# A change to a kernel

A Trainium2 kernel in raw Bass. Each change is traced through the code before it is run; then its result is given, and at the end why.

## The inputs

From the reference program:

~~~python
D_MODEL = 2048
BATCH = 1
SEQ = 256
DEPTH = 1
HEAD_DIM = 64
N_HEADS_SWA = 16
N_KV_SWA = 2
N_HEADS_FOX = 16
WINDOW = 128
BLOCK = 128
D_FF = 5632
CONV_WIDTH = 3
EPS = 1e-6
D_SWA = N_HEADS_SWA * HEAD_DIM
D_KV_SWA = N_KV_SWA * HEAD_DIM
D_FOX = N_HEADS_FOX * HEAD_DIM
D_MIX = D_SWA + D_FOX
D_IN = D_SWA + 2 * D_KV_SWA + 3 * D_FOX + N_HEADS_FOX
CTX_LEN = 256
GRID_W = 64
N_Q_HEADS = D_MODEL // (2 * HEAD_DIM)
N_KV_HEADS = N_Q_HEADS // 4
ATTN_WIDTH = N_Q_HEADS * HEAD_DIM
KV_WIDTH = N_KV_HEADS * HEAD_DIM
POOL_WINDOWS = (2, 4, 8, 16)
POOL_GROUPS = len(POOL_WINDOWS)
POOL_WIDTH = D_MODEL - ATTN_WIDTH
POOL_GROUP_DIM = POOL_WIDTH // POOL_GROUPS
MIX_WIDTH = ATTN_WIDTH + POOL_WIDTH
IN_WIDTH = ATTN_WIDTH + 2 * KV_WIDTH + POOL_WIDTH
D_FF_2 = 4 * D_MODEL
ROPE_BASE = 10000.0
N_MOD = 6
NEG_INF = -1e30
_drawn_inputs = setup_inputs
def setup_inputs(seed=0):
    out = dict(first_inputs(seed))
    for name, value in second_inputs(seed + 1).items():
        if name != "x":
            out[name + "_2"] = value
    return out
def setup_inputs(seed=0):
    import zlib
    import numpy as np
    out = dict(_drawn_inputs(seed))
    spreads = {}
    factors = {'conv_b': 3.515,
     'ctx_2': 6.005,
     'norm_attn_w_2': 8.0,
     'norm_mlp_w_2': 8.0,
     'b_ada_2': 2.928,
     'attn_sink_2': 8.0,
     'pool_scale_2': 4.858,
     'final_norm_w_2': 2.91}
    for name, (base, spread) in spreads.items():
        noise = np.random.default_rng([zlib.crc32(name.encode()), seed]).standard_normal(out[name].shape)
        drawn = base * np.exp(spread * noise) if base else spread * noise
        out[name] = __import__('jax').numpy.asarray(drawn.astype(out[name].dtype))
    for name, factor in factors.items():
        out[name] = (out[name] * factor).astype(out[name].dtype)
    return out
~~~

## The kernel

This version passes the check below. Parts that the changes do not touch are left out, as marked.

~~~python
from contextlib import ExitStack
import numpy as np
import concourse.bass as bass
from concourse import mybir
F32 = mybir.dt.float32
F32R = mybir.dt.float32r
ALU = mybir.AluOpType
ACT = mybir.ActivationFunctionType
AX_X = mybir.AxisListType.X
P = 128
TOK = 256
NB = TOK // P
D = 2048
KT = D // P
# ... lines 15 to 17 left out
N = 512
# ... lines 19 to 32 left out
FF2 = 8192
GROUPS2 = 4
WINDOWS = (2, 4, 8, 16)
# ... lines 36 to 42 stand in the diff
NEG = -1e30
C_ID, C_QS, C_TRI, C_ONE, C_ALI, C_CAU, C_MASK, C_COS, C_SIN, C_END = 0, 128, 136, 264, 392, 776, 1160, 2184, 2312, 2440
SLOPES = 2.0 ** (-8.0 * np.arange(1, HEADS + 1) / HEADS)
PV = DH + 1
BIG = 3e38
PHASES = [("in1", 9, 4), ("out1", 4, 4), ("up1a", 8, 4), ("down1a", 4, 4), ("up1b", 8, 4), ("down1b", 4, 4),
          ("up1c", 6, 4), ("down1c", 4, 3), ("in2", 5, 4), ("out2", 4, 4), ("mlp2", 32, 4)]
FIRST_LOAD, FIRST_EVAC = {}, {}
_l = _e = 0
for _name, _n, _per in PHASES:
    FIRST_LOAD[_name], FIRST_EVAC[_name] = _l, _e
# ... lines 54 to 58 left out
def constants():
# ... lines 60 to 83 left out
    for g, w in enumerate(WINDOWS):
        lo, hi = np.clip(q - w // 2, 0, TOK), np.clip(q - w // 2 + w, 0, TOK)
        pool[:, g, :] = ((s >= lo) & (s < hi)) / (hi - lo).astype(np.float32) - (s == q)
    return t, np.ascontiguousarray(pool.reshape(NB, P, len(WINDOWS) * TOK).transpose(1, 0, 2))
def build(nc, a):
    ctx = ExitStack()
# ... lines 90 to 95 left out
    KB_ = 1024
# ... lines 97 to 120 left out
    h_hi = place("h_hi", [P, KT, TOK], "h", dt=F32R)
    h_lo = place("h_lo", [P, KT, TOK], "h", 16 * KB_, F32R)
# ... lines 123 to 162 left out
    cx = p2[:, :, N:]
    final_row = place("final_row", [P, D], "ada")
    junk = place("junk", [P, N], "tmp", 8 * KB_)
    stage = place("stage", [P, 7, P], "y", 4 * KB_)
    consts = small("consts", [P, P + 8])
    ident, qscale = consts[:, 0:P], consts[:, P:P + 8]
    select = nc.alloc_sbuf_tensor_at("select", [P, HEADS], F32R, offset=small_at[0])
    small_at[0] += 64
    gains = small("gains", [P, 120])
    premix = small("premix", [P, KT])
# ... lines 173 to 175 left out
    silu = small("silu", [P, 2, KT])
    comb = small("comb", [P, KT])
    combc = small("combc", [P, KT])
# ... lines 179 to 182 left out
    dots = small("dots", [P, 2, NB, 4])
    sums = small("sums", [P, 4])
    unused = small("unused", [P, 1])
    rstd = small("rstd", [P, 4])
    rstdx = small("rstdx", [P, NB])
    rstdc = small("rstdc", [P, NB])
    sq = small("sq", [P, NB, 4])
    sqc = small("sqc", [P, NB, 4])
# ... lines 191 to 201 left out
    grow = small("grow", [16, P])
    G = ctx.enter_context(nc.psum_tensor("G", [P, 4, N], F32))
    T = ctx.enter_context(nc.psum_tensor("T", [P, 4, N], F32))
    def sem(name):
        return ctx.enter_context(nc.semaphore(name))
    x_in = [sem(f"x_in{g}") for g in range(4)]
    pre_in, pre_turned, pre_ready, pre_hi = sem("pre_in"), sem("pre_turned"), sem("pre_ready"), sem("pre_hi")
    table_in, vec_in, vec2_in, misc_in = sem("table_in"), sem("vec_in"), sem("vec2_in"), sem("misc_in")
    raw_full = [sem(f"raw_full{i}") for i in range(8)]
    hi_ready, lo_ready, step_done = sem("hi_ready"), sem("lo_ready"), sem("step_done")
    bank_evac = sem("bank_evac")
    turned, up_read = sem("turned"), sem("up_read")
    base_ready, tap1, gelu_done, conv_used, a_first, a_ready = (
        sem("base_ready"), sem("tap1"), sem("gelu_done"), sem("conv_used"), sem("a_first"), sem("a_ready"))
    vec_turned, vec2_turned, cols_ready, cols2_ready, silu_e = (
        sem("vec_turned"), sem("vec2_turned"), sem("cols_ready"), sem("cols2_ready"), sem("silu_e"))
    ada_full = [sem("ada_full0"), sem("ada_full1")]
    ada_used, ada_summed, ada_col, ada_zero = sem("ada_used"), sem("ada_summed"), sem("ada_col"), sem("ada_zero")
    squared, mean_ready, root_ready, rstd_ready = sem("squared"), sem("mean_ready"), sem("root_ready"), sem("rstd_ready")
    xn_act, xn_dve, prep_turned, tmp_act, tmp_dve, prep_hi, h_ready = (
# ... lines 222 to 229 stand in the diff
        sem("z_ready"), sem("e_ready"), sem("e1_ready"), sem("l_ready"), sem("lf_ready"), sem("c_done"), sem("c_ready"))
    qk_turned, qk_act, qk_dve = sem("qk_turned"), sem("qk_act"), sem("qk_dve")
    s_ready, es_in, masked, es_ready, p_ready, pt_turned, pt_act, pt_dve, pt_used, o_evac = (
        sem("s_ready"), sem("es_in"), sem("masked"), sem("es_ready"), sem("p_ready"), sem("pt_turned"),
        sem("pt_act"), sem("pt_dve"), sem("pt_used"), sem("o_evac"))
    dup_ready, rope_done, pooled_mm, pooled_ev = (
        sem("dup_ready"), sem("rope_done"), sem("pooled_mm"), sem("pooled_ev"))
    g_turned, g_copied, g_stored = sem("g_turned"), sem("g_copied"), sem("g_stored")
    out_ready, out_act, out_stored = sem("out_ready"), sem("out_act"), sem("out_stored")
    row_summed, row_added = sem("row_summed"), sem("row_added")
# ... lines 240 to 245 left out
    w_up2, w_down2 = tiles(a["w_mlp_up_2"][0]), tiles(a["w_mlp_down_2"][0])
    w_ada = tiles(a["w_ada_2"][0])
    def tokens(t):
# ... lines 249 to 259 stand in the diff
        return T[:, q % 4, :]
    def split_tmp(q):
        return conv[:, 2 * (q % 2):2 * (q % 2) + 2, :].rearrange("p a b -> p (a b)")
# ... lines 263 to 276 left out
    def _(sp):
# ... lines 278 to 344 left out
    def _(pool):
# ... lines 346 to 356 left out
        for k in range(3):
            pool.dma_start(stage[0:CTS, 1 + k, :], a["conv_w"][0, k].rearrange("(t p) -> t p", p=P)).then_inc(vec2_in, 16)
        pool.dma_start(stage[0:CTS, 4, :], a["conv_b"][0].rearrange("(t p) -> t p", p=P)).then_inc(vec2_in, 16)
        pool.dma_start(stage[0:96, 5, :], a["b_ada_2"][0].rearrange("(t p) -> t p", p=P)).then_inc(vec2_in, 16)
        pool.memset(ada_acc[:], 0.0).then_inc(ada_zero, 1)
        pool.wait_ge(x_in[3], 16)
        def ada(run):
            q, first, count = ADA_RUNS[run]
            part, n = ADA_ORDER[q][0], ADA_BASE[run]
            def tile(t, half, wait):
                if wait is not None:
                    pool.wait_ge(ada_used, wait)
                pool.dma_start(ada_tiles(run)[:, half, :],
                               w_ada[:, bass.ds(t + first // 2, 1), part * D + half * ADA_HALF:part * D + (half + 1) * ADA_HALF]
                               .rearrange("p a n -> p (a n)")).then_inc(ada_full[half], 16)
            if run == 0:
                tile(0, 0, None)
                tile(0, 1, None)
                with pool.Fori(1, count // 2) as t:
                    tile(t, 0, t * 2 - 1)
                    tile(t, 1, t * 2)
            else:
                with pool.Fori(0, count // 2) as t:
                    tile(t, 0, t * 2 + (n - 1))
                    tile(t, 1, t * 2 + n)
        def load_row(src):
            pool.dma_start(row[:], src.broadcast_to([P, D])).then_inc(row_full, 16)
        ada(0)
        pool.wait_ge(squared, SQUARED["in1"])
        pool.wait_ge(h_ready, PREP["in1"] + UNITS)
        pool.memset(vx1[:], 1.0).then_inc(v_ones, 1)
        pool.wait_ge(bank_evac, FIRST_EVAC["out1"])
        pool.dma_start(tab1[:], a["table"][:, C_TRI:C_MASK]).then_inc(tab1_in, 16)
# ... lines 390 to 393 left out
        ada(1)
        pool.wait_ge(o_evac, 16)
        pool.wait_ge(squared, SQUARED["out1b"])
        load_row(a["post_mix_g"])
# ... lines 398 to 417 stand in the diff
        pool.dma_start(tab2[:], a["table"][:, C_MASK:C_END]).then_inc(tab2_in, 16)
        pool.wait_ge(bank_evac, FIRST_EVAC["in2"] + 6)
        pool.memset(vx2[:], 1.0).then_inc(v_ones, 1)
        pool.wait_ge(bank_evac, FIRST_EVAC["out2"])
        pool.dma_start(pool_a[:], a["pool_table"].rearrange("p b (g t) -> p b g t", g=4)).then_inc(pool_in, 16)
        pool.dma_start(pool_w[:], a["pool_w_2"][0].rearrange("g (c p) d -> p g c d", p=P)).then_inc(pool_in, 16)
# ... lines 424 to 427 left out
        pool.dma_start(final_row[:], a["final_norm_w_2"].rearrange("(a n) -> a n", a=1).broadcast_to([P, D])).then_inc(final_in, 16)
        pool.memset(ada_acc5[:], 0.0).then_inc(y_zero, 1)
        pool.wait_ge(bank_evac, FIRST_EVAC["mlp2"])
        load_row(a["b_ada_2"][:, 5 * D:6 * D])
        pool.wait_ge(prep_turned, PREP["up2"] + UNITS)
# ... lines 433 to 435 left out
    def _(act):
        act.dma_start(consts[:], a["table"][:, C_ID:C_TRI]).then_inc(table_in, 16)
        act.dma_start(stage[0:KT, 6, :], a["pre_mix_g"][0].rearrange("(t p) -> t p", p=P)).then_inc(pre_in, 16)
        taken = [0]
        def square(src, total, out=junk):
            if taken[0]:
                act.wait_ge(squared, taken[0])
            act.activation(out[:], src, ACT.Square, accum_out=total).then_inc(squared, 1)
            taken[0] += 1
        def squares(g, src, out=junk, sums=sq):
            for b in range(NB):
                square(src(b), sums[:, b, g:g + 1], out)
        def root(name, at=0):
            act.wait_ge(mean_ready, STAT[name] + 1)
            act.activation(ssq[:, 4 + at:4 + at + NB], ssq[:, at:at + NB], ACT.Sqrt).then_inc(root_ready, 1)
        def sqrt_table():
            act.activation(unused[:], ones_col[:], ACT.Sqrt)
        def scale_rows(src, dst, r):
            def scale(q):
                cols = slice(q * UCOLS, q * UCOLS + UCOLS)
                act.activation(dst[:, 0, cols], src[:, 0, cols], ACT.Copy, scale=r(q)).then_inc(xn_act, 1)
            return scale
        def high(name, q, gain, hi, k0=0):
            act.wait_ge(prep_turned, PREP[name] + q + 1)
            if gain is None:
                ins = act.activation(pair_of(hi, q), bank(q), ACT.Copy)
            else:
                for j in range(2):
                    k = 2 * q + j
                    ins = act.activation(hi[:, k, :], bank(q)[:, TOK * j:TOK * j + TOK], ACT.Copy,
                                         scale=gain[:, k - k0:k - k0 + 1])
            ins.then_inc(prep_hi, 1)
        def high_shifted(name, q, gain, shift, hi):
# ... lines 469 to 477 left out
            act.activation(pair_of(hi, q), split_tmp(q), ACT.Copy).then_inc(prep_hi, 1)
        def hi(s, d=0):
            act.wait_ge(raw_full[s % 8], 32 * (s // 8 + 1) + d * 4)
            if s >= 4:
                act.wait_ge(step_done, s - 3 + d)
            act.activation(w_hi[:, s % 4], raw[:, s % 8],
                           ACT.Copy).then_inc(hi_ready, 1)
        def his(s, n, d=0):
            for k in range(n):
                if s + k < STEPS:
                    hi(s + k, d)
        def body(s, d=0, post=None, n=8):
            his(s + 3, 3, d)
            if post:
                post[0]()
            his(s + 6, 1, d)
            if post:
                post[1]()
            his(s + 7, n - 4, d)
        def evac(dst, parity, func=ACT.Copy, width=N, s=None, d=0, scaled=False):
            act.wait_ge(step_done, s + d)
# ... lines 499 to 534 stand in the diff
                body(s0 + 8 * c, i * 16)
                in1_evac(c, i)
        body(s0 + 64)
        evac(lambda b: p1[:, b, 8 * N:W_IN1], 0, width=W_IN1 - 8 * N, s=s0 + 72, scaled=True)
        act.wait_ge(bank_evac, FIRST_EVAC["out1"])
# ... lines 540 to 543 left out
        act.activation(lf[:], z[:], ACT.Exp, scale=-1.0).then_inc(e_ready, 1)
# ... lines 545 to 558 left out
        def exps1(j):
# ... lines 560 to 566 left out
            if j < 8:
                act.wait_ge(es_in, j + 1)
                act.activation(es[:, j % 4, :], es[:, j % 4, :], ACT.Exp).then_inc(es_ready, 1)
# ... lines 570 to 582 left out
        s0 = 2 * FIRST_LOAD["out1"]
        scale = scale_rows(o1, o1, lambda q: rstd[:, q // 4 * NB:q // 4 * NB + 1])
        root("out1a")
        act.wait_ge(rstd_ready, STAT["out1a"] + 1)
# ... lines 587 to 593 left out
        act.wait_ge(rstd_ready, STAT["out1b"] + 1)
# ... lines 595 to 614 left out
        square(G[:, 3, :], sq[:, 1, 3:4])
        root("y1")
        def new_squares(name):
            def take(g):
                act.wait_ge(x_new, X_NEW[name] + g + 1 if name != "up1" else X_NEW[name] + 2 * g + 2)
                squares(g, lambda b: x[:, b, g * N:g * N + N])
            return take
# ... lines 622 to 646 stand in the diff
            evac(lambda b: u_buf[:, b, :], c % 2, func, s=e, d=d, scaled=func == ACT.Copy)
        def post1(u, tile, du=0, dt=0):
            def taps():
                act.wait_ge(turned, u + 1 + du)
                if u >= 1:
                    act.wait_ge(conv_used, u + du)
                for j in range(CK):
                    t = (tile + j) if j < 2 else (CT1 + tile + j - 2)
                    ins = act.activation(conv[:, j, :], tt(0)[:, j, :], ACT.Identity,
                                         scale=convw[:, 2, bass.ds(t + dt, 1)], bias=convw[:, 3, bass.ds(t + dt, 1)])
                ins.then_inc(base_ready, 1)
            def gelu():
# ... lines 659 to 678 stand in the diff
            if g == "a":
                for g4 in range(4):
                    new_squares("up1")(g4)
                    if g4 < 3:
                        hi(s0 + 8 + g4)
                root("up1")
                act.wait_ge(rstd_ready, STAT["up1"] + 1)
# ... lines 686 to 688 left out
            body(s0 + 8, 0, post1(u0, tile))
            up_evac(1, s0 + 16, 0, ACT.Copy)
            with act.Fori(0, n // 2 - 1) as i:
                for c in range(2):
                    body(s0 + 16 + 8 * c, i * 16, post1(u0 + 1 + c, tile + 2 + 2 * c, i * 2, i * 4))
                    up_evac(c, s0 + 24 + 8 * c, i * 16, ACT.Copy)
            tile += 2 * n
# ... lines 696 to 702 stand in the diff
        square(u_buf[:, 0, :], dots[:, 0, 0, 3:4])
        act.wait_ge(bank_evac, FIRST_EVAC["in2"])
        square(y[:, 1, 3 * N:4 * N], sq[:, 1, 3:4])
        act.wait_ge(crossed, 5)
        square(u_buf[:, 1, :], dots[:, 0, 1, 3:4])
        root("y2")
        root("in2")
        scale = scale_rows(x, y, lambda q: rstdx[:, 0:1])
        act.wait_ge(rstd_ready, STAT["in2"] + 1)
# ... lines 712 to 715 left out
        s0 = 2 * FIRST_LOAD["in2"]
# ... lines 717 to 723 left out
        for k, col in enumerate((0, N, K2, U2, U2 + N)):
# ... lines 725 to 733 left out
            if k == 2:
                evac(lambda b: c2[:, b, :], 1, s=s0 + 8 * k + 8)
                act.wait_ge(bank_evac, FIRST_EVAC["in2"] + 8)
# ... lines 737 to 771 left out
        s0 = 2 * FIRST_LOAD["out2"]
# ... lines 773 to 790 left out
        s0, u0 = 2 * FIRST_LOAD["mlp2"], UP0["mlp2"]
# ... lines 792 to 797 left out
        def group2(s, u, d, du, begun=False, last=False):
# ... lines 799 to 808 left out
        group2(s0, u0, 0, 0, begun=True)
# ... lines 810 to 822 left out
    def _(dve):
# ... lines 824 to 828 left out
        def lo(s, d=0):
            if s >= STEPS:
                return
            dve.wait_ge(hi_ready, s + 1 + d)
            dve.tensor_tensor(w_lo[:, s % 4], raw[:, s % 8],
                              w_hi[:, s % 4].bitcast(F32), ALU.subtract).then_inc(lo_ready, 1)
        def los(s, n, d=0):
            for k in range(n):
                lo(s + k, d)
        def ada_op(run, k, d=0, dt=0):
            q, first, _ = ADA_RUNS[run]
# ... lines 840 to 859 left out
        def root(name, dst, width=D, at=0, parts=slice(0, 4), keep=None, sums=sq, meanwhile=None):
            k, cols = STAT[name], slice(at, at + NB)
            dve.wait_ge(squared, SQUARED[name])
            raw_sums = ssq[:, cols] if keep is None else keep
            link(dve.tensor_reduce(raw_sums, sums[:, :, parts], AX_X, ALU.add))
            dve.tensor_scalar(ssq[:, cols], raw_sums, 1.0 / width, EPS, ALU.mult, ALU.add).then_inc(mean_ready, 1)
            if meanwhile is not None:
                meanwhile()
            dve.wait_ge(root_ready, k + 1)
            dve.reciprocal(dst, ssq[:, 4 + at:4 + at + NB]).then_inc(rstd_ready, 1)
            dve.wait_ge(rstd_ready, k + 1)
        def scale_rows(src, dst, r, blocks=(1,)):
            def scale(q):
                cols = slice(q * UCOLS, q * UCOLS + UCOLS)
                for b in blocks:
                    ins = dve.tensor_scalar(dst[:, b, cols], src[:, b, cols], r(q, b), None, ALU.mult)
                ins.then_inc(xn_dve, 1)
            return scale
        def low(name, q, gain, hi, lo_out, k0=0):
            dve.wait_ge(prep_hi, PREP[name] + q + 1)
            if gain is None:
                ins = dve.tensor_tensor(pair_of(lo_out, q), bank(q), pair_of(hi, q).bitcast(F32), ALU.subtract)
            else:
                for j in range(2):
                    k = 2 * q + j
                    ins = dve.scalar_tensor_tensor(out=lo_out[:, k, :], in0=bank(q)[:, TOK * j:TOK * j + TOK],
                                                   scalar=gain[:, k - k0:k - k0 + 1], in1=hi[:, k, :].bitcast(F32),
                                                   op0=ALU.mult, op1=ALU.subtract)
            ins.then_inc(h_ready, 1)
        def low_shifted(name, q, hi, lo_out):
            dve.wait_ge(prep_hi, PREP[name] + q + 1)
            dve.tensor_tensor(pair_of(lo_out, q), split_tmp(q), pair_of(hi, q).bitcast(F32), ALU.subtract).then_inc(h_ready, 1)
        dve.memset(ones_col[:], 1.0)
# ... lines 893 to 912 stand in the diff
            link(dve.tensor_scalar(flat, flat, 1.0, None, ALU.add))
            link(dve.reciprocal(flat, flat))
            link(dve.tensor_tensor(flat, flat, gains[:, 0:32], ALU.mult))
        def in1_tile(k, i=0):
            half = k % 2
            dve.wait_ge(ada_full[half], 16 + i * 32 + 16 * (k // 2))
            for c in range(2):
                ins = dve.scalar_tensor_tensor(out=ada_acc[:, c, half, :], in0=ada_w[:, half, :],
                                               scalar=silu[:, c, bass.ds(i * 2 + k // 2, 1)],
# ... lines 922 to 933 stand in the diff
                if k % 2 == 1:
                    in1_tile(2 + k // 2, i)
        los(s0 + 67, 4)
        in1_tile(30)
        los(s0 + 71, 4)
        dve.wait_ge(vec2_turned, 1)
        dve.tensor_copy(convw[:].rearrange("p a b -> p (a b)"), T[:, 1, 0:4 * CTS])
        dve.tensor_copy(bada[:], T[:, 2, 0:96]).then_inc(cols2_ready, 1)
        dve.wait_ge(cols2_ready, 1)
        dve.memset(lf48[:], 0.0)
        dve.wait_ge(bank_evac, FIRST_EVAC["out1"])
# ... lines 945 to 1019 left out
        for j in range(HEADS):
# ... lines 1021 to 1023 left out
            dve.tensor_copy(pt1[:, (2 * j + 1) % 4, :], T[:, 1, 0:3 * P]).then_inc(pt_dve, 1)
# ... lines 1025 to 1033 left out
        scale = scale_rows(o1, o1, lambda q, b: rstd[:, q // 4 * NB + b:q // 4 * NB + b + 1])
# ... lines 1035 to 1039 left out
        s0 = 2 * FIRST_LOAD["out1"]
# ... lines 1041 to 1049 left out
        low("out1", 6, gains[:, GRP:], h_hi, h_lo)
        low("out1", 7, gains[:, GRP:], h_hi, h_lo)
        lo(s0 + 5)
        def weighed(c, b):
            dve.tensor_tensor(y[:, b, c * N:c * N + N], G[:, 2 * (c % 2) + b, :], row[:, c * N:c * N + N],
                              ALU.mult).then_inc(bank_evac, 1)
        tile = 0
# ... lines 1057 to 1063 stand in the diff
                dve.wait_ge(row_full, 16)
            if c < 3:
                dve.wait_ge(squared, SQUARED["out1b"] + 2 * c + 2)
                for b in range(NB):
                    weighed(c, b)
        dve.wait_ge(squared, SQUARED["y1"] - 1)
        weighed(3, 0)
        dve.wait_ge(x_again, 16)
        root("y1", rstd[:, 0:NB], meanwhile=lambda: weighed(3, 1))
        dve.wait_ge(bank_evac, FIRST_EVAC["up1a"])
        def residual(q, z=None):
            cols = slice(q * UCOLS, q * UCOLS + UCOLS)
            for b in range(NB):
                src = y[:, b, cols] if z is None else z(b)
                ins = dve.scalar_tensor_tensor(out=x[:, b, cols], in0=src, scalar=rstd[:, b:b + 1], in1=x[:, b, cols],
                                               op0=ALU.mult, op1=ALU.add)
            ins.then_inc(x_new, 1)
        def begin(s, rows, low):
            rows(0)
            rows(1)
            rows(2)
            low(0)
# ... lines 1086 to 1105 stand in the diff
            adas = list(adas)
            for k in range(k0, n):
                lo(s + 3 + k, d)
                if post and k == 2:
                    post[0]()
                elif post and k == 3:
                    post[1]()
                elif not post or k >= 4:
                    left = n - k if not post else n - max(k, 4)
                    for _ in range(-(-len(adas) // left)):
                        ada_op(*adas.pop(0))
        def post1(u, tile, a_tile, du=0, dt=0):
            def taps():
                dve.wait_ge(base_ready, u + 1 + du)
                for tap in (1, 0):
                    k = 2 - tap
                    for j in range(CK):
                        t = (tile + j) if j < 2 else (CT1 + tile + j - 2)
                        ins = dve.scalar_tensor_tensor(out=conv[:, j, k:TOK], in0=tt(0)[:, j, 0:TOK - k],
                                                       scalar=convw[:, tap, bass.ds(t + dt, 1)], in1=conv[:, j, k:TOK],
                                                       op0=ALU.mult, op1=ALU.add)
                    if tap:
                        ins.then_inc(tap1, 1)
                        dve.wait_ge(tap1, u + 1 + du)
                ins.then_inc(up_read, 1)
            def product():
                hi, lo_ = (t[:, bass.ds(a_tile + dt, 2), :] for t in (a_hi, a_lo))
                dve.wait_ge(gelu_done, u + 1 + du)
                dve.tensor_tensor(prod[:], conv[:, 0:2, :], conv[:, 2:4, :], ALU.mult).then_inc(conv_used, 1)
                dve.wait_ge(conv_used, u + 1 + du)
                dve.tensor_copy(hi, prod[:]).then_inc(a_first, 1)
                dve.wait_ge(a_first, u + 1 + du)
                dve.tensor_tensor(lo_, prod[:], hi.bitcast(F32), ALU.subtract).then_inc(a_ready, 1)
            return taps, product
        def down_evac(c, e, d=0):
            dve.wait_ge(step_done, e + d)
            for b in range(NB):
                dve.tensor_tensor(y[:, b, c * N:c * N + N], y[:, b, c * N:c * N + N], G[:, 2 * (c % 2) + b, :],
                                  ALU.add).then_inc(bank_evac, 1)
# ... lines 1145 to 1151 stand in the diff
            dve.wait_ge(crossed, c + 1)
            for b in range(NB):
                cross(c, b, y[:, b, cols])
        def cross(c, b, z):
# ... lines 1156 to 1178 stand in the diff
                root("up1", rstdx[:], keep=xx[:])
                link(dve.tensor_scalar(xx[:], xx[:], D * EPS, None, ALU.add))
                dve.wait_ge(y_zero, 1)
            if n == 8:
                with dve.Fori(0, n - 1) as i:
                    body(s0 + 8, i * 8, post1(u0, tile, 0, i, i * 2),
                         adas=[(run_up, first + k, i * each, i * (each // 2)) for k in range(each)])
            else:
                for c in range(1, n):
                    body(s0 + 8 * c, 0, post1(u0 + c - 1, tile + 2 * c - 2, 2 * c - 2),
                         adas=[(run_up, first + each * (c - 1) + k) for k in range(each)])
# ... lines 1190 to 1204 stand in the diff
            else:
                dve.wait_ge(step_done, 2 * FIRST_LOAD["in2"])
            dve.tensor_tensor(y[:, b, 3 * N:4 * N], y[:, b, 3 * N:4 * N], G[:, 2 + b, :], ALU.add).then_inc(bank_evac, 1)
            dve.wait_ge(bank_evac, FIRST_EVAC["in2"] - NB + b + 1)
            dve.tensor_tensor(u_buf[:, b, :], y[:, b, 3 * N:4 * N], row[:, 3 * N:4 * N], ALU.mult).then_inc(crossed, 1)
            dve.wait_ge(crossed, 3 + b + 1)
            cross(3, b, u_buf[:, b, :])
        root("y2", rstd[:, 0:NB])
        dve.wait_ge(squared, SQUARED["in2"])
# ... lines 1214 to 1220 left out
        dve.tensor_scalar(ssq[:, 0:NB], sums[:, 0:NB], D * EPS, 1.0 / D, ALU.max, ALU.mult).then_inc(mean_ready, 1)
        dve.wait_ge(root_ready, STAT["in2"] + 1)
        dve.reciprocal(rstdx[:], ssq[:, 4:4 + NB]).then_inc(rstd_ready, 1)
        dve.wait_ge(rstd_ready, STAT["in2"] + 1)
# ... lines 1225 to 1248 left out
        s0 = 2 * FIRST_LOAD["in2"]
# ... lines 1250 to 1292 left out
        s0 = 2 * FIRST_LOAD["out2"]
# ... lines 1294 to 1332 left out
        def group2(s, u, d, du, first=0, dk=0, dt=0, begun=False, last=False):
            for c in range(4):
                body(s + 8 * c, d, post2(u + c - 1, c - 1, du) if c else None,
                     adas=[(ADA_LAST, first + 2 * c + k, dk, dt) for k in range(2)], k0=5 if begun and c == 0 else 0)
# ... lines 1337 to 1384 left out
        s0, u0 = 2 * FIRST_LOAD["mlp2"], UP0["mlp2"]
        dve.wait_ge(y_zero, 2)
        group2(s0, u0, 0, 0, begun=True)
# ... lines 1388 to 1391 left out
        for b in range(NB):
            for c in (0, 2):
                dve.tensor_scalar(y[:, b, c * N:c * N + N], y[:, b, c * N:c * N + N], rstdx[:, b:b + 1], None,
                                  ALU.mult).then_inc(out_ready, 1)
    @block.tensor
    def _(pe):
        def step(s, parity, acts, kt, first, last, ready=None, d=0, width=N):
# ... lines 1399 to 1413 left out
        def steps(s, k0, k1, parity, acts, ready, e=None, d=0, de=0, per=8, width=N):
            if k0 == 0 and e is not None and not (isinstance(e, int) and e <= 0):
                pe.wait_ge(bank_evac, e + de)
            for k in range(k0, k1):
                step(s + k, parity, acts, STEPK * k, k == 0, k == per - 1, ready(k), d, width)
        def prepped(name):
            return lambda k: (h_ready, PREP[name] + k + 1)
# ... lines 1421 to 1431 stand in the diff
                pe.wait_ge(x_in[q // 2], 16)
            if q >= 4:
                pe.wait_ge(h_ready, PREP[name] + q - 3)
            for j in range(2):
                for b in range(NB):
                    mm = pe.transpose(bank(q)[:, TOK * j + b * P:TOK * j + b * P + P],
                                      src[:, b, (2 * q + j) * P:(2 * q + j + 1) * P], ident)
            mm.then_inc(prep_turned, 1)
        def turns(name, src, first=0, last=UNITS):
            for q in range(first, last):
                turn(name, src, q)
# ... lines 1443 to 1450 left out
        def last_steps(s, acts, kt, ready):
# ... lines 1452 to 1455 left out
            for b in range(NB):
                for k in range(2):
                    for j in range(STEPK):
                        wh, wl = w_hi[:, (s + k) % 4, j, :], w_lo[:, (s + k) % 4, j, :]
                        hi, lo = acts
# ... lines 1461 to 1478 left out
                pe.wait_ge(ada_col, q)
            for c in range(len(accs(q))):
                ada_part(q, c)
# ... lines 1482 to 1500 stand in the diff
            for c in range(2):
                steps(s0 + 16 + 8 * c, 0, 8, c, H, r, 2 * (c + 1), i * 16, i * 4)
        steps(s0 + 64, 0, 8, 0, H, r, 14, width=W_IN1 - 8 * N)
        pe.wait_ge(vec2_in, 16 * 5)
        for k in range(4):
            pe.transpose(T[:, 1, k * CTS:(k + 1) * CTS], stage[0:CTS, 1 + k, :], ident[0:CTS, 0:CTS])
        pe.transpose(T[:, 2, 0:96], stage[0:96, 5, :], ident[0:96, 0:96]).then_inc(vec2_turned, 1)
# ... lines 1508 to 1510 left out
        for g in range(7):
            if g == 2:
                pe.wait_ge(tab1_in, 16)
                pe.wait_ge(lf_ready, 1)
                pe.matmul(G[0:48, 1, 0:TOK], lf48[:, 0, :], tab1[:, TRI:TRI + TOK], start=True, stop=False)
                pe.matmul(G[0:48, 1, P:TOK], lf48[:, 1, :], tab1[:, TRI:TRI + P], start=False, stop=True).then_inc(c_done, 1)
# ... lines 1517 to 1591 left out
        s0, e0, r = 2 * FIRST_LOAD["out1"], FIRST_EVAC["out1"], prepped("out1")
# ... lines 1593 to 1609 left out
        for g, n, fin_up, fin_down in (("a", 8, None, 1), ("b", 8, 2, 3), ("c", 6, None, 4)):
            s0, e0, u0, r = 2 * FIRST_LOAD["up1" + g], FIRST_EVAC["up1" + g], UP0["up1" + g], prepped("up1")
            sd, ed = 2 * FIRST_LOAD["down1" + g], FIRST_EVAC["down1" + g]
            per = 8 if n == 8 else 6
# ... lines 1614 to 1644 left out
        s0, e0, r = 2 * FIRST_LOAD["in2"], FIRST_EVAC["in2"], prepped("in2")
# ... lines 1646 to 1728 left out
        s0, e0, r = 2 * FIRST_LOAD["out2"], FIRST_EVAC["out2"], prepped("out2")
# ... lines 1730 to 1746 left out
        s0, e0, u0, r = 2 * FIRST_LOAD["mlp2"], FIRST_EVAC["mlp2"], UP0["mlp2"], prepped("up2")
# ... lines 1748 to 1766 left out
        group2(s0, e0, u0, begun=3)
# ... lines 1768 to 1789 left out
~~~

## The check

Each version is built for the chip and then run in the instruction-level simulator with its race detector on. The run must end, and the outputs must be finite and agree with the reference within bounds. A version can fail by a data race, a semaphore race, a deadlock, NaN or inf, wrong values, a read of memory that it has not written, or a refusal by the build. The simulator fills memory that was never written with NaN and refuses most reads of bytes that still belong to an earlier tile.

## Change 1, to the kernel above

~~~diff
--- before.py
+++ after.py
@@ -36,7 +36,7 @@
 PG = 256
 ADA_HALF = 1024
 ADA_ORDER = ((0, (0, 1)), (3, (2,)), (1, (0, 1)), (4, (2,)), (2, (0,)), (5, (0,)))
-ADA_RUNS = ((0, 0, 32), (2, 0, 2), (2, 2, 14), (1, 0, 32), (2, 16, 16), (3, 0, 32), (4, 0, 16), (4, 16, 16), (5, 0, 32))
+ADA_RUNS = ((0, 0, 32), (2, 0, 2), (2, 2, 14), (1, 0, 2), (1, 2, 30), (2, 16, 16), (3, 0, 32), (4, 0, 16), (4, 16, 16), (5, 0, 32))
 ADA_LAST = len(ADA_RUNS) - 1
 ADA_BASE = [sum(r[2] for r in ADA_RUNS[:n]) for n in range(len(ADA_RUNS))]
 ADA_END = [max(b + r[2] for b, r in zip(ADA_BASE, ADA_RUNS) if r[0] == q) for q in range(len(ADA_ORDER))]
@@ -222,8 +222,8 @@
         sem("xn_act"), sem("xn_dve"), sem("prep_turned"), sem("tmp_act"), sem("tmp_dve"), sem("prep_hi"), sem("h_ready"))
     x_new, crossed, block_done = sem("x_new"), sem("crossed"), sem("block_done")
     vchain = sem("vchain")
-    row_full, x_again, ctx_in, ctx_scaled, tab1_in, tab2_in, pool_in, final_in = (
-        sem("row_full"), sem("x_again"), sem("ctx_in"), sem("ctx_scaled"), sem("tab1_in"), sem("tab2_in"), sem("pool_in"), sem("final_in"))
+    row_full, x_again, ctx_in, tab1_in, tab2_in, pool_in, final_in = (
+        sem("row_full"), sem("x_again"), sem("ctx_in"), sem("tab1_in"), sem("tab2_in"), sem("pool_in"), sem("final_in"))
     y_zero, v_ones, va_ready, vb_ready, v2_ready = (
         sem("y_zero"), sem("v_ones"), sem("va_ready"), sem("vb_ready"), sem("v2_ready"))
     z_ready, e_ready, e1_ready, l_ready, lf_ready, c_done, c_ready = (
@@ -249,11 +249,11 @@
         return t[0].rearrange("(b p) n -> p b n", p=P)
     C_C, C_CTX, PRE_MIX, GRP, PRE_FFN, NORM_A, NORM_M, POOL_S = [16 * i for i in range(8)]
     PREP = {"in1": 0, "out1": 8, "up1": 16, "in2": 24, "ctx": 32, "out2": 40, "up2": 48}
-    NORMED = {"out1": 0, "in2": 8, "up2": 16}
+    NORMED = {"out1": 0, "ctx": 8, "in2": 16, "up2": 24}
     SHIFTED = {"in2": 0, "ctx": 8, "up2": 16}
     X_NEW = {"up1": 0, "in2": 8, "out2": 16, "final": 21}
     STAT = {"in1": 0, "out1a": 1, "out1b": 2, "y1": 3, "up1": 4, "ctx": 5, "y2": 6, "in2": 7, "up2": 8, "final": 9}
-    SQUARED = {"in1": 8, "out1a": 12, "out1b": 16, "y1": 24, "up1": 32, "ctx": 52, "y2": 55, "in2": 56, "up2": 64, "final": 72}
+    SQUARED = {"in1": 8, "out1a": 12, "out1b": 16, "y1": 24, "up1": 32, "ctx": 48, "y2": 55, "in2": 56, "up2": 64, "final": 72}
     UNITS = 8
     UCOLS = 2 * P
     def bank(q):
@@ -398,20 +398,16 @@
         pool.wait_ge(prep_turned, PREP["out1"] + UNITS)
         pool.dma_start(x[:], tokens(a["x"])).then_inc(x_again, 16)
         ada(2)
+        ada(3)
         pool.wait_ge(x_new, X_NEW["up1"] + UNITS)
         pool.memset(y[:], 0.0).then_inc(y_zero, 1)
-        for run in range(3, 7):
+        for run in range(4, 8):
             ada(run)
         pool.wait_ge(ada_col, 4)
         load_row(a["post_ffn_g"])
-        ada(7)
+        ada(8)
         pool.wait_ge(ada_col, 5)
         pool.dma_start(cx, tokens(a["ctx_2"])).then_inc(ctx_in, 16)
-        pool.wait_ge(ctx_in, 16)
-        pool.wait_ge(squared, SQUARED["ctx"])
-        pool.wait_ge(rstd_ready, STAT["ctx"] + 1)
-        for b in range(NB):
-            pool.tensor_scalar(cx[:, b, :], cx[:, b, :], rstdc[:, b:b + 1], None, ALU.mult).then_inc(ctx_scaled, 1)
         pool.wait_ge(g_copied, 1)
         pool.dma_start(ada_rows.rearrange("r (t p) -> t (r p)", p=P), grow[:]).then_inc(g_stored, 16)
         pool.wait_ge(h_ready, PREP["ctx"] + UNITS)
@@ -499,36 +495,44 @@
             for b in range(NB):
                 scale = rstdx[:, b:b + 1] if scaled else 1.0
                 act.activation(dst(b), G[:, 2 * parity + b, 0:width], func, scale=scale).then_inc(bank_evac, 1)
+        act.wait_ge(table_in, 16)
+        act.activation(unused[:], ident[:, 0:1], ACT.Exp)
         act.wait_ge(pre_ready, 1)
-        for q in range(4):
+        s0 = 2 * FIRST_LOAD["in1"]
+        def first_high(q):
             high("in1", q, premix, h_hi)
-        his(0, 4)
-        high("in1", 4, premix, h_hi)
-        high("in1", 5, premix, h_hi)
-        his(4, 1)
-        high("in1", 6, premix, h_hi)
-        high("in1", 7, premix, h_hi)
-        his(5, 2)
-        def first_squares(g0):
-            def take():
-                if g0 == 0:
-                    act.wait_ge(cols_ready, 1)
-                    act.activation(silu[:].rearrange("p a b -> p (a b)"), gains[:, 0:32], ACT.Exp,
-                                   scale=-1.0).then_inc(silu_e, 1)
-                for g in range(g0, g0 + 2):
-                    squares(g, lambda b: x[:, b, g * N:g * N + N])
-            return take
+        def x_squares(g):
+            squares(g, lambda b: x[:, b, g * N:g * N + N])
+        first_high(0)
+        hi(s0)
+        first_high(1)
+        hi(s0 + 1)
+        first_high(2)
+        first_high(3)
+        act.wait_ge(cols_ready, 1)
+        act.activation(silu[:].rearrange("p a b -> p (a b)"), gains[:, 0:32], ACT.Exp, scale=-1.0).then_inc(silu_e, 1)
+        his(s0 + 2, 3)
+        first_high(4)
+        first_high(5)
+        hi(s0 + 5)
+        first_high(6)
+        first_high(7)
+        his(s0 + 6, 2)
+        x_squares(0)
+        hi(s0 + 8)
+        x_squares(1)
+        hi(s0 + 9)
+        x_squares(2)
+        hi(s0 + 10)
+        x_squares(3)
+        root("in1")
+        his(s0 + 11, 3)
         s0 = 2 * FIRST_LOAD["in1"]
         def in1_evac(c, i=0):
             evac(lambda b: p1[:, b, bass.ds(i * (2 * N) + c * N, N)], c, s=s0 + 8 * c + 8, d=i * 16, scaled=True)
-        first_squares(0)()
-        his(s0 + 7, 1)
-        first_squares(2)()
-        his(s0 + 8, 3)
-        root("in1")
         act.wait_ge(rstd_ready, STAT["in1"] + 1)
         in1_evac(0)
-        body(s0 + 8)
+        his(s0 + 14, 5)
         in1_evac(1)
         with act.Fori(1, 4) as i:
             for c in range(2):
@@ -622,25 +626,25 @@
         def begin(s, high, scale=lambda q: None):
             scale(0)
             scale(1)
+            high(0)
             scale(2)
-            high(0)
+            high(1)
             scale(3)
-            high(1)
+            high(2)
+            scale(4)
             hi(s + 2)
-            scale(4)
-            high(2)
             scale(5)
+            high(3)
+            high(4)
+            scale(6)
+            scale(7)
             hi(s + 3)
-            scale(6)
-            high(3)
-            scale(7)
-            high(4)
+            high(5)
             hi(s + 4)
-            high(5)
+            high(6)
             hi(s + 5)
-            high(6)
+            high(7)
             hi(s + 6)
-            high(7)
             hi(s + 7)
         begin(2 * FIRST_LOAD["up1a"], lambda q: high("up1", q, gains[:, PRE_FFN:], h_hi))
         def up_evac(c, e, d, func):
@@ -659,20 +663,45 @@
                 act.wait_ge(up_read, u + 1 + du)
                 act.activation(conv[:, 0:2, :], conv[:, 0:2, :], ACT.Gelu_apprx_tanh).then_inc(gelu_done, 1)
             return taps, gelu
-        def norms(c):
-            def both():
-                act.wait_ge(bank_evac, FIRST_EVAC["down1c"] + 2 * c + 2)
-                squares(c, lambda b: y[:, b, c * N:c * N + N])
-                act.wait_ge(crossed, c + 1)
-                squares(c, lambda b: y[:, b, c * N:c * N + N], sums=dots[:, 0])
-            def context():
-                if c >= 1:
-                    act.wait_ge(ctx_in, 16)
-                    for g in (2 * c - 2, 2 * c - 1):
-                        squares(g, lambda b: cx[:, b, g * N:g * N + N], sums=sqc)
-                if c == 2:
-                    root("ctx")
-            return both, context
+        def y_squares(c):
+            act.wait_ge(bank_evac, FIRST_EVAC["down1c"] + 2 * c + 2)
+            squares(c, lambda b: y[:, b, c * N:c * N + N])
+            act.wait_ge(crossed, c + 1)
+            squares(c, lambda b: y[:, b, c * N:c * N + N], sums=dots[:, 0])
+        def ctx_squares(g):
+            squares(g, lambda b: cx[:, b, g * N:g * N + N], sums=sqc)
+        ctx_scale = scale_rows(cx, cx, lambda q: rstdc[:, 0:1])
+        def down_body(s, c):
+            if c == 1:
+                his(s + 3, 3)
+                y_squares(0)
+                his(s + 6, 3)
+            elif c == 2:
+                act.wait_ge(ctx_in, 16)
+                hi(s + 3)
+                ctx_squares(0)
+                hi(s + 4)
+                ctx_squares(1)
+                hi(s + 5)
+                y_squares(1)
+                hi(s + 6)
+                ctx_squares(2)
+                hi(s + 7)
+                ctx_squares(3)
+                hi(s + 8)
+            else:
+                hi(s + 3)
+                root("ctx")
+                hi(s + 4)
+                act.wait_ge(rstd_ready, STAT["ctx"] + 1)
+                for q in range(4):
+                    ctx_scale(q)
+                hi(s + 5)
+                y_squares(2)
+                hi(s + 6)
+                for q in range(4, UNITS):
+                    ctx_scale(q)
+                hi(s + 7)
         tile = 0
         for g, n in zip("abc", UPS1):
             s0, u0 = 2 * FIRST_LOAD["up1" + g], UP0["up1" + g]
@@ -696,7 +725,10 @@
             s0, per = 2 * FIRST_LOAD["down1" + g], 8 if n == 8 else 6
             body(s0, 0, post1(u0 + n - 1, tile - 2), per)
             for c in range(1, 4):
-                body(s0 + per * c, post=norms(c - 1) if n == 6 else None, n=5 if n == 6 and c == 3 else per)
+                if n == 6:
+                    down_body(s0 + per * c, c)
+                else:
+                    body(s0 + per * c, n=per)
         act.wait_ge(bank_evac, FIRST_EVAC["in2"] - 1)
         square(y[:, 0, 3 * N:4 * N], sq[:, 0, 3:4])
         act.wait_ge(crossed, 4)
@@ -893,20 +925,10 @@
         dve.wait_ge(pre_turned, 1)
         dve.tensor_copy(premix[:], G[:, 3, 0:KT]).then_inc(pre_ready, 1)
         dve.wait_ge(pre_ready, 1)
-        for q in range(4):
+        s0 = 2 * FIRST_LOAD["in1"]
+        def first_low(q):
             low("in1", q, premix, h_hi, h_lo)
-        los(0, 4)
-        low("in1", 4, premix, h_hi, h_lo)
-        low("in1", 5, premix, h_hi, h_lo)
-        lo(4)
-        low("in1", 6, premix, h_hi, h_lo)
-        low("in1", 7, premix, h_hi, h_lo)
-        los(5, 2)
-        s0 = 2 * FIRST_LOAD["in1"]
         def silu_columns():
-            dve.wait_ge(vec_turned, 1)
-            dve.tensor_copy(gains[:], G[:, 3, P:P + 120]).then_inc(cols_ready, 1)
-            dve.wait_ge(cols_ready, 1)
             dve.wait_ge(silu_e, 1)
             dve.wait_ge(ada_zero, 1)
             flat = silu[:].rearrange("p a b -> p (a b)")
@@ -922,12 +944,27 @@
                                                in1=ada_acc[:, c, half, :], op0=ALU.mult, op1=ALU.add)
             ins.then_inc(ada_used, 1)
             dve.wait_ge(ada_used, i * 4 + k + 1)
+        first_low(0)
+        lo(s0)
+        first_low(1)
+        lo(s0 + 1)
+        dve.wait_ge(vec_turned, 1)
+        dve.tensor_copy(gains[:], G[:, 3, P:P + 120]).then_inc(cols_ready, 1)
+        dve.wait_ge(cols_ready, 1)
+        first_low(2)
+        first_low(3)
+        los(s0 + 2, 3)
+        first_low(4)
+        first_low(5)
         silu_columns()
-        los(s0 + 7, 2)
+        lo(s0 + 5)
+        first_low(6)
+        first_low(7)
+        los(s0 + 6, 3)
         in1_tile(0)
         los(s0 + 9, 2)
+        root("in1", rstdx[:])
         in1_tile(1)
-        root("in1", rstdx[:])
         with dve.Fori(0, 7) as i:
             for k in range(8):
                 lo(s0 + 11 + k, i * 8)
@@ -1057,7 +1094,7 @@
         for c in range(4):
             for k in range(3 if c == 0 else 0, 7 if c == 3 else 8):
                 lo(s0 + 8 * c + 3 + k)
-                if (k in (5, 7) if c == 0 else k in (0, 1, 2, 3) if c == 3 else k % 2):
+                if (k in (3, 5, 7) if c == 0 else k in (1, 3, 5) if c == 3 else k % 2):
                     ada_op(2, tile)
                     tile += 1
             if c == 0:
@@ -1086,20 +1123,20 @@
             rows(3)
             low(1)
             rows(4)
-            lo(s + 2)
             low(2)
             rows(5)
-            lo(s + 3)
+            lo(s + 2)
             rows(6)
             low(3)
             rows(7)
             low(4)
+            lo(s + 3)
+            low(5)
             lo(s + 4)
-            low(5)
+            low(6)
             lo(s + 5)
-            low(6)
+            low(7)
             lo(s + 6)
-            low(7)
             lo(s + 7)
         begin(2 * FIRST_LOAD["up1a"], residual, lambda q: low("up1", q, gains[:, PRE_FFN:], h_hi, h_lo))
         def body(s, d=0, post=None, n=8, adas=(), k0=0):
@@ -1145,7 +1182,7 @@
         def times_row(c):
             if c == 0:
                 dve.wait_ge(row_full, 32)
-            dve.wait_ge(squared, SQUARED["up1"] + (2, 6, 14)[c])
+            dve.wait_ge(squared, SQUARED["up1"] + (2, 10, 18)[c])
             cols = slice(c * N, c * N + N)
             dve.tensor_tensor(y[:, :, cols], y[:, :, cols], row[:, cols].unsqueeze(1).broadcast_to([P, NB, N]),
                               ALU.mult).then_inc(crossed, 1)
@@ -1156,23 +1193,41 @@
             link(dve.tensor_tensor_reduce(out=conv[:, 0:2, :].rearrange("p a b -> p (a b)"), in0=z, in1=x[:, b, c * N:c * N + N],
                                           scale=2.0, scalar=0.0, op0=ALU.mult, op1=ALU.add,
                                           accum_out=dots[:, 1, b, c:c + 1]))
-        def rowed(c):
-            def turned_row():
-                if c == 1:
-                    dve.wait_ge(g_turned, 1)
-                    dve.tensor_copy(grow[:], T[0:16, 3, 0:P]).then_inc(g_copied, 1)
-                if c == 2:
-                    root("ctx", rstdc[:], sums=sqc)
-            return lambda: times_row(c), turned_row
+        def down_body(s, c):
+            if c == 1:
+                los(s + 3, 3)
+                times_row(0)
+                lo(s + 6)
+                combine(comb, NORM_A, 1)
+                combine(combc, NORM_A, 7)
+                los(s + 7, 2)
+            elif c == 2:
+                los(s + 3, 3)
+                dve.wait_ge(g_turned, 1)
+                dve.tensor_copy(grow[:], T[0:16, 3, 0:P]).then_inc(g_copied, 1)
+                lo(s + 6)
+                times_row(1)
+                los(s + 7, 2)
+            else:
+                lo(s + 3)
+                root("ctx", rstdc[:], sums=sqc)
+                los(s + 4, 2)
+                times_row(2)
+                lo(s + 6)
+                for q in range(UNITS):
+                    ctx_scale(q)
+                lo(s + 7)
+        ctx_scale = scale_rows(cx, cx, lambda q, b: rstdc[:, b:b + 1])
         def combine(dst, norm, part):
             link(dve.tensor_scalar(dst[:], adac[:, part, :], 1.0, None, ALU.add))
             link(dve.tensor_tensor(dst[:], dst[:], gains[:, norm:norm + KT], ALU.mult))
         tile = 0
-        for g, n, run_up, run_down, fin_up, fin_down in (("a", 8, 3, 4, None, 1), ("b", 8, 5, 6, 2, 3),
-                                                         ("c", 6, 7, None, None, 4)):
+        for g, n, run_up, run_down, fin_up, fin_down in (("a", 8, 4, 5, None, 1), ("b", 8, 6, 7, 2, 3),
+                                                         ("c", 6, 8, None, None, 4)):
             s0, u0 = 2 * FIRST_LOAD["up1" + g], UP0["up1" + g]
-            first, each = (4, 4) if n == 8 else (1, 3)
-            body(s0, adas=[(run_up, k) for k in range(first)], k0=5 if g == "a" else 0)
+            first, each = {"a": (2, 4), "b": (4, 4), "c": (1, 3)}[g]
+            begun = [(3, 0), (3, 1)] if g == "a" else []
+            body(s0, adas=begun + [(run_up, k) for k in range(first)], k0=5 if g == "a" else 0)
             if fin_up is not None:
                 ada_finish(fin_up)
             if g == "a":
@@ -1190,15 +1245,15 @@
             tile += 2 * n
             s0, per = 2 * FIRST_LOAD["down1" + g], 8 if n == 8 else 6
             for c in range(4):
-                post = post1(u0 + n - 1, tile - 2, 2 * n - 2) if c == 0 else rowed(c - 1) if n == 6 else None
-                body(s0 + per * c, 0, post, 5 if n == 6 and c == 3 else per,
-                     adas=[(run_down, 4 * c + k) for k in range(4)] if run_down is not None else ())
+                if n == 6 and c:
+                    down_body(s0 + per * c, c)
+                else:
+                    body(s0 + per * c, 0, post1(u0 + n - 1, tile - 2, 2 * n - 2) if c == 0 else None, per,
+                         adas=[(run_down, 4 * c + k) for k in range(4)] if run_down is not None else ())
                 if n == 8 or c < 3:
                     down_evac(c, s0 + per * c + per)
                 if c == 0 and fin_down is not None:
                     ada_finish(fin_down)
-        combine(comb, NORM_A, 1)
-        combine(combc, NORM_A, 7)
         for b in range(NB):
             if b == 0:
                 dve.wait_ge(block_done, 2)
@@ -1421,11 +1476,9 @@
         H, A = [(h_hi, h_lo)], [(a_hi, a_lo)]
         def turn(name, src, q):
             if name in NORMED:
-                if name in ("out1", "in2"):
+                if name != "up2":
                     pe.wait_ge(xn_act, NORMED[name] + q + 1)
                 pe.wait_ge(xn_dve, NORMED[name] + q + 1)
-            if name == "ctx" and q == 0:
-                pe.wait_ge(ctx_scaled, NB)
             if name == "up1":
                 pe.wait_ge(x_new, X_NEW[name] + q + 1)
             if name == "in1" and q % 2 == 0:
@@ -1482,19 +1535,25 @@
         def first_sum(c):
             pe.wait_ge(ada_used, ADA_END[0])
             ada_part(0, c)
+        def keep_busy(n):
+            for _ in range(n):
+                pe.transpose(G[:, 2, 0:P], ident, ident)
         pe.wait_ge(table_in, 16)
+        keep_busy(2)
+        turns("in1", x, 0, 1)
         pe.wait_ge(pre_in, 16)
         pe.transpose(G[:, 3, 0:KT], stage[0:KT, 6, :], ident[0:KT, 0:KT]).then_inc(pre_turned, 1)
-        turns("in1", x, 0, 4)
+        turns("in1", x, 1, 4)
+        pe.wait_ge(pre_ready, 1)
+        pe.wait_ge(vec_in, 16 * 9)
+        pe.transpose(G[:, 3, P:P + 120], stage[0:120, 0, :], ident[0:120, 0:120]).then_inc(vec_turned, 1)
+        keep_busy(6)
         s0, r = 2 * FIRST_LOAD["in1"], prepped("in1")
         steps(s0, 0, 2, 0, H, r)
         turns("in1", x, 4, 6)
         steps(s0, 2, 3, 0, H, r)
         turns("in1", x, 6, 8)
-        steps(s0, 3, 4, 0, H, r)
-        pe.wait_ge(vec_in, 16 * 9)
-        pe.transpose(G[:, 3, P:P + 120], stage[0:120, 0, :], ident[0:120, 0:120]).then_inc(vec_turned, 1)
-        steps(s0, 4, 8, 0, H, r)
+        steps(s0, 3, 8, 0, H, r)
         pe.wait_ge(cols_ready, 1)
         steps(s0 + 8, 0, 8, 1, H, r)
         with pe.Fori(0, 3) as i:
~~~

### Trace

1. The hunks in order.
   - `ADA_RUNS`: the q=1 run splits into (1,0,2) and (1,2,30). Later runs move up one index.
   - Semaphores: `ctx_scaled` goes.
   - Tables: `NORMED` gains "ctx" at 8, with in2 at 16 and up2 at 24. `SQUARED["ctx"]` goes from 52 to 48.
   - Pool: `ada(3)` comes earlier, and the scaling of `cx` is removed.
   - ACT start: an Exp into `unused`, then a new interleave of `first_high`, `hi` and `x_squares`.
   - ACT `begin`: reordered. ACT `down_body` replaces `norms` in down1c and scales `cx` block 0.
   - DVE start: reordered. The out1 ada slots move, `begin` is reordered, and the `times_row` thresholds become (2, 10, 18).
   - DVE `down_body` replaces `rowed`, scales `cx` block 1 and takes in the two `combine` calls. Ada run numbers shift.
   - PE: `turn` waits on `xn_act` for ctx. `keep_busy` writes G bank 2. The vec transpose into G bank 3 comes earlier.

2. Ada counts. The bases are 0, 32, 34, 48, 50, 80, 96, 128, 144, 160. Run 2 needs 14 operations, and the out1 slots give 3+4+4+3 = 14. Run 3 is the pair `begun`. Run 4 takes 2 + 7*4 = 30, run 6 takes 4 + 28 = 32, run 8 takes 1 + 5*3 = 16, and runs 5 and 7 take 16 each. `ADA_END[1]` is 50+30 = 80, as it was at 48+32. Pool's `ada(3)` waits for `ada_used` 47 and 48, both met by run 2. The body of `ada_tiles` is left out, so its use of the run index cannot be judged. The counts agree.

3. Start on PE. Does `keep_busy` damage a live bank? It writes `G[:, 2, 0:P]`. Step parity 0 uses banks 0 and 1, and the pre and vec columns are in bank 3. Bank 2 is next written by `steps(s0 + 8, ..., 1, ...)` on the same engine, and the Trainium skill's PSUM page says matmuls start and complete in program order. Could the vec transpose collide with DVE's read of `G[:, 3, 0:KT]`? `pe.wait_ge(pre_ready, 1)` stands before it. No fault there.

4. Start on ACT and DVE. ACT emits hi 0, 1, then `silu` after `cols_ready`, then 2-4, 5, 6-7, 8, 9, 10. DVE copies `gains` after lo 0 and 1, before anything that needs hi 2, so `cols_ready` arrives. DVE `silu_columns` waits for `silu_e`, already issued by ACT before hi 2. hi(4) needs `step_done` 1, which needs only lo 0 and h unit 0. hi(10) needs 7 steps done, and DVE has lo through 8 by then. DVE `root("in1")` follows lo 10 and needs `squared` 8, issued by ACT after hi 10. hi(13) needs step_done 10, with lo through 10 given. `his(s0 + 14, 5)` ends at 18, and the loop's first body starts at 19. `x_squares(0)` follows `first_high(7)`, whose turned units imply all four `x_in` waits on PE. The start runs through.

5. `begin`. ACT now takes high(3) and high(4) ahead of hi(s+3). DVE has rows 0-7 interleaved, so PE's turn 4 finds its `xn_dve` 5 (or `x_new` 5) and h unit 0 ready. hi(s+3) waits for `step_done` s, whose weights were split earlier. The order of PE steps and turns is left out, so only the ACT-DVE pairing can be closed: each lo(s+k) follows DVE operations that need no later hi.

6. Counts of `squared` in down1c, from 32. `y_squares(0)` gives 34 then 36. ctx 0 and 1 give 40. `y_squares(1)` gives 42 then 44. ctx 2 and 3 give 48, matching `SQUARED["ctx"]`. `y_squares(2)` gives 50 then 52. The `times_row` waits of 34, 42 and 50 match the first half of each. The last four squares give 56, so 55 and 56 for y2 and in2 stand.

7. Scaling of `cx`. ACT writes block 0 after `rstd_ready`, which follows DVE's wait for `squared` 48, so all squares of `cx` and the ctx load are complete. DVE writes block 1 after the same root. PE waits for `xn_act` and `xn_dve` at 8+q+1. ctx is scaled before in2, as the new bases say. No race shows.

8. down1c, c=1, s = s0+6. ACT: hi s+3..s+5, `y_squares(0)`, which waits for `crossed` 1, then hi s+6..s+8. DVE: lo s+3..s+5, `times_row(0)`, which raises `crossed` to 1, then lo(s+6). The increment precedes the first lo that needs a hi behind ACT's wait. This closes.

9. down1c, c=2, s = s0+12. Is the same order kept?
   - ACT: `hi(s + 3)`, `ctx_squares(0)`, `hi(s + 4)`, `ctx_squares(1)`, `hi(s + 5)`, `y_squares(1)`, `hi(s + 6)`.
   - DVE: `los(s + 3, 3)`, the `g_turned` wait and copy to `grow`, `lo(s + 6)`, `times_row(1)`, `los(s + 7, 2)`.
   - `y_squares(1)` has `act.wait_ge(crossed, c + 1)`, so `crossed` must reach 2. After c=1 it is 1. The next increment is in `times_row(1)` on DVE.
   - `lo(s + 6)` has `dve.wait_ge(hi_ready, s + 1 + d)`, here hi_ready >= s+7. ACT has emitted hi through s+5, so `hi_ready` is s+6. The next one, `hi(s + 6)`, is behind the wait for `crossed` 2.
   
   ACT waits for DVE's `times_row(1)`, and DVE waits for ACT's `hi(s + 6)`.

10. Does anything break the cycle? The early return `s >= STEPS` does not apply, because in2, out2 and mlp2 still follow. Other increments of `crossed` stand later on DVE, in `times_row(2)` and in the `for b in range(NB)` block. `hi_ready` is raised only by `hi` on ACT. PE can finish the steps through s+5, and that raises neither semaphore. The removed code had `post[0]()` with `times_row` after lo(s+5) and before lo(s+6), facing ACT's both() between hi(s+5) and hi(s+6). The new c=2 branch puts one lo in front of it.

11. down1c, c=3. DVE: lo(s+3), root, lo s+4 and s+5, `times_row(2)`, lo(s+6). ACT: hi(s+3), root, hi(s+4), scales, hi(s+5), `y_squares(2)`, hi(s+6). This order would be sound, but it is not reached.

12. Forecast: the count changes, the start and the `cx` scaling hold as far as the printed lines go. The c=2 branch of `down_body` holds a two-engine cycle, `crossed` 2 against `hi_ready` s0+19, certain on every schedule. The run should stop in down1c with ACT and DVE waiting on each other, before any output is stored.

Verdict before the run: it deadlocks (chance of passing: 2 in 100).

### Result

The version deadlocked.

~~~text
DeadlockException: Deadlock detected!
simulate(): machine quiescent with 11 timeline(s) still parked — deadlock:
  Core 0: ACT waits for DVE, DVE waits for ACT.
  The program has branches, so an instruction said to be still to come may never run.
  Core 0: ACT is stuck at I-4285 (EventSemaphore, just before kernel.py:439): crossed (Sem155) is 1 and must be >= 2. DVE I-7559 (TensorTensor, kernel.py:1187) would add 1, but comes 1 instruction after I-7557, where DVE is stuck; 3 more instructions would add to it.
  Core 0: DVE is stuck at I-7557 (TensorTensor, kernel.py:865): hi_ready (Sem120) is 362 and must be >= 363. ACT I-4291 (Activation, kernel.py:479) would add 1, but comes 4 instructions after I-4285, where ACT is stuck; 269 more instructions would add to it.
  Core 0: PE is stuck at I-14498 (EventSemaphore, just before kernel.py:1465): hi_ready (Sem120) is 362 and must be >= 363. ACT I-4291 (Activation, kernel.py:479) would add 1, but comes 4 instructions after I-4285, where ACT is stuck; 269 more instructions would add to it.
~~~

## Trying a fix

Step 9 found it: ACT, with `crossed` at 1, needs 2 from `times_row(1)`; DVE, with `hi_ready` at 362, needs 363 at `lo(s + 6)`. PE waits for the same 363. `times_row(1)` must come first, as `down_body` does for c=1 and c=3.

~~~diff
--- before.py
+++ after.py
@@ -1206,6 +1206,6 @@
                 dve.wait_ge(g_turned, 1)
                 dve.tensor_copy(grow[:], T[0:16, 3, 0:P]).then_inc(g_copied, 1)
+                times_row(1)
                 lo(s + 6)
-                times_row(1)
                 los(s + 7, 2)
             else:
~~~

`times_row(1)` waits for `squared` 42, which ACT raises before its wait for `crossed` 2, so the cycle opens and `hi(s + 6)` follows. No count changes. DVE had already passed `g_turned` in the failed run, so that wait holds. The remaining risk is a fault behind the deadlock, in the scaling of `cx` or the turns of ctx, whose surroundings are partly left out; the printed counts there agree. Chance of passing: 88 in 100.

The patched version passed the check.

The pass confirms that the branch and the rest of the program now run to the end with outputs in bounds; the patched version was not run on a chip. Swapping the two lines cures the cycle and gives up no part of the change. `lo(s + 6)` now also waits behind `times_row(1)`. The new start, `begin` and `cx` scaling were not tested one by one. The printed branches for c=1 and c=3 need no mending.

## Why change 1 failed

The code and the message decide it: each engine takes its stream in order, so two waits, each ahead of the increment that the other needs, never end when no other increment that can still run meets either of them. Before the change, `body` called `post[0]()` right after `lo(s + 5)` on DVE, which faced ACT's call between `hi(s + 5)` and `hi(s + 6)`.

A chip would hang too (not run): the Trainium skill's "Debugging Trainium Hangs" names an unsatisfiable set of semaphore waits as a cause of hangs.

The trace in hindsight. Step 9 decided it, by setting the two c=2 branches side by side, and step 10 closed the escape routes. Steps 6 and 7 gave the counts of `squared` and the `cx` waits, which the patched version keeps and passes with. Step 2 left `ada_tiles` open, and step 5 left the order of PE steps and turns in `begin` open, both resting on left-out lines. The patched version keeps those parts, so the simulator accepts them for this run; for a chip that is not run. The trace named no second fault.

To carry over. When the order of waits and increments on two engines changes, as in unrolling a body helper by hand, pair the two streams: a wait must not come before an increment that the other engine awaits ahead of the only increment that can end that wait. Here a `lo` on DVE must not come before the DVE increment that ACT awaits ahead of the matching `hi`.
